# Two-stage transformer block with several attention branches and gated feed-forward

A Trainium2 kernel in Tile, and a series of changes to it. Each change is traced through the code, then its result is given.

The kernel normalises 512 token rows, runs attention and gating stages on split float32r operands, and ends in a gated feed-forward of eleven `Pair` objects, each of which forms its gate and up products from seven block products. Weights and raw tiles come in by DMA. ScalarE and VectorE (for some weight parts GpSimd) split them into a high and a low part, and in `mm3` TensorE accumulates three products per term in one of eight PSUM tiles. SBUF tiles share slots by tag, such as `k8`, `k4`, `kf` and `k2`, and a slot passes on once the last reader of its tile is done. Python-level queues decide the order in which instructions are written: `dense` generators advanced by `step`, and deferred closures run by `spend` or `flush`. The scheduler derives semaphore waits from the recorded reads and writes of the tiles.

## The inputs

The reference program's inputs, by name, type and shape:

~~~text
x: float32 [1, 512, 1024]
norm_g: float32 [1, 1024]
w_in: float32 [1, 1024, 3864]
diff_q_norm_g: float32 [1, 64]
diff_k_norm_g: float32 [1, 64]
diff_lambda_q1: float32 [1, 64]
diff_lambda_k1: float32 [1, 64]
diff_lambda_q2: float32 [1, 64]
diff_lambda_k2: float32 [1, 64]
diff_subln_g: float32 [1, 128]
nsa_q_norm_g: float32 [1, 64]
nsa_k_norm_g: float32 [1, 3, 64]
cmp_pos: float32 [1, 2, 32, 64]
cmp_w1: float32 [1, 2, 2048, 256]
cmp_b1: float32 [1, 2, 256]
cmp_w2: float32 [1, 2, 256, 64]
w_out: float32 [1, 1024, 1024]
g_mix_2: float32 [1, 1024]
w_in_2: float32 [1, 1024, 4808]
b_gate_2: float32 [1, 2048]
conv_w_2: float32 [1, 3, 512]
w_branch_a_2: float32 [1, 512, 1024]
w_branch_b_2: float32 [1, 512, 1024]
w_out_2: float32 [1, 1024, 1024]
rel_bias_2: float32 [32, 8]
g_ffn_2: float32 [1, 1024]
w_ffn_gate_2: float32 [1, 1024, 2816]
w_ffn_up_2: float32 [1, 1024, 2816]
w_ffn_down_2: float32 [1, 2816, 1024]
g_final_2: float32 [1024]
~~~

## The kernel

This version passes the check below. Parts that the changes do not touch are left out, as marked.

~~~python
import contextlib
import heapq
import math
import concourse.bass as bass
import concourse.tile as tile
from concourse import mybir
from concourse.masks import make_identity
F32 = mybir.dt.float32
F32R = mybir.dt.float32r
AF = mybir.ActivationFunctionType
OP = mybir.AluOpType
AX = mybir.AxisListType.X
P = 128
T = 512
NT = 4
D = 1024
EPS = 1e-6
NEG = -1e30
TAKEN = -3e38
D_FF = 2816
LAG1, LAG2, DEPTH, AHEAD = 12000, 4000, 8, 2
LAG = {"hid": 6000, "qr": 7500, "kr": 4000, "q": 6000, "k": 11000, "nk": 9500, "i": 6500, "h": 8000, "pc": 7500, "od": 4000, "or": 3000}
FILL = {"b": 900, "c0": 1200, "c1": 2800, "d0": 2000, "d1": 2000, "d2": 500, "d3": 100, "i": 1100, "n0": 1000, "n1": 600, "n2": 1000, "n3": 5100, "t": 1900}
WAHEAD, LOADS, DNS = 3, 6, 4000.0
RAWS = 2
KF = ("11", "21")
SEQ = "d0 d1 n0 n1 n2 d2 d3 n3"
DRAIN = True
CMPAT = 1
ORDER = "dk0 dQ0 kvc dv0 nQ0:01 nkv0:01 dz nkv1 nz nQ1 dQ1 dk1 dv1"
POOL = {"s": 3, "d": 0, "n": 1, "i": 2, "t": 3, "b": 1, "f": 1}
WARM = 24
XP = 2
SPLITS = 3000
BOTH = 0
TAIL = {"d": 1, "n": 0, "b": 2, "c": 0}
BUFS = {"k8": 13, "k4": 13, "kf": 3, "k2": 19, "kh": 4, "sm": 28}
def span(i):
    return (i + 1) * P
class Kernel:
    def __init__(self, tc, pool, psum, dram, h):
        self.tc = tc
        self.nc = tc.nc
        self.pool = pool
        self.psum = psum
        self.dram = dram
        self.h = h
        self.clock = 0.0
        self.pending = []
        self.tails = []
        self.serial = 0
        self.queue = []
        self.after = None
        self.busy = False
        self.done = set()
        self.units = []
        self.raws = {}
        self.parts = {}
        self.loaded = 0
        self.split = 0
        self.taken = 0
        self.phase = "s"
        self.credit = 0.0
        self.filling = False
    def t(self, cls, shape, dt=F32, name="w"):
        return self.pool.tile(shape, dt, name=name, tag=cls, bufs=BUFS[cls])
    def const(self, shape, name, dt=F32):
        return self.pool.tile(shape, dt, name=name, tag="c_" + name, bufs=1)
    def ps(self, shape, dt=F32, name="ps"):
        return self.psum.tile(shape, dt, name=name, tag="ps", bufs=8)
    def spend(self, ns):
# ... lines 72 to 74 left out
        self.busy = True
        while self.pending and self.pending[0][0] <= self.clock:
            fn = heapq.heappop(self.pending)[3]
            fn()
        self.busy = False
    def advance(self):
        self.spend(max(0.0, self.pending[0][0] - self.clock))
    def defer(self, ns, fn, tag=None):
        heapq.heappush(self.pending, (self.clock + ns, self.serial, tag, fn))
        self.serial += 1
    def flush(self, tag=None):
        was, self.busy = self.busy, True
        while True:
            due = [e for e in self.pending if tag is None or e[2] == tag]
            if not due:
                break
            e = min(due, key=lambda e: e[:2])
            self.pending.remove(e)
            heapq.heapify(self.pending)
            e[3]()
        self.busy = was
    def drain(self, tag=None):
        while any(tag is None or e[2] == tag for e in self.pending):
            if not self.step():
                self.advance()
    def dense(self, tag, gen):
        self.queue.append((tag, gen, self.after))
    def step(self):
        while self.queue:
            tag, gen, after = self.queue[0]
            if after is not None and after not in self.done:
                return False
            try:
                next(gen)
                return True
            except StopIteration:
                self.queue.pop(0)
                self.done.add(tag)
        return False
    def later(self, fn, keep):
        self.tails.append(fn)
        while len(self.tails) > keep:
            self.tails.pop(0)()
        return fn
    def settle(self, fn=None):
        while self.tails if fn is None else fn in self.tails:
            self.tails.pop(0)()
    def fill(self, ns):
        self.credit = min(self.credit + ns, ns + 1300)
        while self.credit > 0 and self.queue:
            self.filling = True
            went = self.step()
            self.filling = False
            if not went:
                break
    def ensure(self, *tags):
        for tag in tags:
            while tag not in self.done:
                assert self.step() or tag in self.done, tag
            self.drain(tag) if DRAIN else self.flush(tag)
    def mm(self, out, lhsT, rhs, start, stop):
        self.nc.tensor.matmul(out, lhsT, rhs, start=start, stop=stop, skip_group_check=True)
# ... lines 137 to 141 left out
    def mm3(self, out, a, b, start, stop):
        (ah, al), (bh, bl) = a, b
        self.mm(out, ah, bh, start, False)
        self.mm(out, ah, bl, False, False)
        self.mm(out, al, bh, False, stop)
    def tr(self, out, in_, ident):
        self.nc.tensor.transpose(out, in_, ident)
        self.cost = getattr(self, "cost", 0.0) + (56.0 if in_.dtype == F32R else 109.0)
    def tick(self):
        c, self.cost = getattr(self, "cost", 0.0), 0.0
        if self.filling and not self.busy:
            self.credit -= c
        self.spend(c)
    def unit(self, srcs, nk, n, cls="k4", ns=5160.0):
        self.units.append((srcs, nk, n, cls, ns))
    def _load(self):
        srcs, nk, n, cls, _ = self.units[self.loaded]
        raw = self.t(cls, [P, nk, n], F32, "raw")
        for c0, ap in srcs:
            self.nc.sync.dma_start(raw[:, :, c0:c0 + ap.shape[-1]], ap)
        self.raws[self.loaded] = raw
        self.loaded += 1
    def _split(self):
        _, nk, n, cls, _ = self.units[self.split]
        raw = self.raws.pop(self.split)
        hi = self.t(cls, [P, nk, n], F32R, "whi")
        lo = self.t(cls, [P, nk, n], F32R, "wlo")
        self.nc.scalar.copy(hi, raw)
        every = POOL[self.phase]
        (self.nc.gpsimd if every and self.split and self.split % every == 0 else self.nc.vector).tensor_tensor(
            lo, raw, hi.bitcast(F32), op=OP.subtract)
        self.parts[self.split] = (hi, lo)
        self.split += 1
    def prefetch(self, ahead):
        while self.loaded < min(max(self.taken, self.split) + ahead, len(self.units)):
            self._load()
    def take(self):
        j = self.taken
        self.taken += 1
        self.prefetch(RAWS)
        while self.split < len(self.units) and (
                self.split <= j or sum(u[4] for u in self.units[j + 1:self.split]) < SPLITS):
            if self.split >= self.loaded:
                if self.split > j:
                    break
                self._load()
            self._split()
            self.prefetch(RAWS)
        return self.parts.pop(j)
def krows(w, k0, nk, c0, n):
    return w[k0 * P:(k0 + nk) * P, c0:c0 + n].rearrange("(k p) n -> p k n", p=P)
def parts_of(total, step):
    out, k = [], 0
    while k < total:
        out.append((k, min(step, total - k)))
        k += step
    return out
def buckets():
    import numpy as np
    n = np.arange(512)
    large = 16 + (np.log(np.maximum(n, 1).astype(np.float32) / np.float32(16))
                  / np.float32(math.log(128 / 16)) * np.float32(16)).astype(np.int32)
    return np.where(n < 16, n, np.minimum(large, 31))
def build(tc, pool, psum, dram, h):
    nc = tc.nc
    K = Kernel(tc, pool, psum, dram, h)
    t, ps, defer, tick = K.t, K.ps, K.defer, K.tick
    V, A, G = nc.vector, nc.scalar, nc.gpsimd
    x = h["x"][0]
    w_in, w_out = h["w_in"][0], h["w_out"][0]
    w_in2, w_out2 = h["w_in_2"][0], h["w_out_2"][0]
    wa, wb = h["w_branch_a_2"][0], h["w_branch_b_2"][0]
    wg, wu, wd = h["w_ffn_gate_2"][0], h["w_ffn_up_2"][0], h["w_ffn_down_2"][0]
    cw1 = h["cmp_w1"][0]
    out = h["out"][0]
    class Lazy(dict):
        def __missing__(self, name):
            self[name] = MAKE[name]()
            return self[name]
    S, MAKE = Lazy(), {}
    def copy(eng, o, i):
        if eng is A:
            A.copy(o, i)
        else:
            eng.tensor_copy(o, i)
    def sm(n=8, name="s"):
        return t("sm", [P, n], F32, name)
    def f32(ap):
        return ap.bitcast(F32)
    def bcast(ap, n):
        return bass.AP(tensor=ap.tensor, offset=ap.offset, ap=[[0, P]] + list(ap.ap))
    def gen_ii(tag, lhs, w, cols, n, parts, evac, packed=True, wr=None, beside=(), cls="k4", ns=5160.0):
        for k0, nk in parts:
            srcs, c = [], 0
            for c0, m in cols:
                srcs.append((c, krows(w, (wr or 0) + k0, nk, c0, m)))
                c += m
            K.unit(srcs, nk, n, cls, ns)
            for piece in beside:
                piece.load()
        per = 2 if packed else 1
        def gen():
            banks = None
            for pi, (k0, nk) in enumerate(parts):
                wh, wl = K.take()
                if banks is None:
                    banks = [ps([P, per, n], name="acc") for _ in range(NT // per)]
                last = pi == len(parts) - 1
                for tt in range(NT):
                    a, bank = tt % per, banks[tt // per]
                    for k in range(nk):
                        K.mm3(bank[:, a, :], lhs(k0 + k, tt), (wh[:, k, :], wl[:, k, :]),
                              pi == 0 and k == 0 and a == 0, last and k == nk - 1)
                    if last and a == per - 1:
                        evac(tt - a, per, bank)
                    tick()
                    yield
                for piece in beside:
                    piece.step()
                    yield
        K.dense(tag, gen())
    def gen_i(tag, rhs, w, tiles, evac, nk=8, base=0):
# ... lines 264 to 282 left out
        K.dense(tag, gen())
    def gen_tt(tag, lhs, w, nk, evac, per=1, cls="k4"):
        blocks = parts_of(nk, per)
        for k0, n in blocks:
            K.unit([(0, krows(w[0], w[1] + k0, n, 0, D))], n, D, cls)
        def gen():
            held = [K.take() for _ in blocks]
            for tt in range(NT):
                banks = [ps([P, T], name="acc") for _ in range(2)]
                for c in range(2):
                    s = slice(c * T, (c + 1) * T)
                    for (k0, n), (wh, wl) in zip(blocks, held):
                        for k in range(n):
                            K.mm3(banks[c], lhs(k0 + k, tt), (wh[:, k, s], wl[:, k, s]),
                                  k0 + k == 0, k0 + k == nk - 1)
                    tick()
                    yield
                evac(tt, banks)
                tick()
                yield
        K.dense(tag, gen())
    def rms_rows(halves, gB, both=False):
        ss, r = sm(2), sm(1)
        xn = [t("k2", [P, T], F32, "xn") for _ in range(2)]
        for c, a in enumerate(halves):
            junk = t("k2", [P, T], F32, "junk")
            A.activation(junk, a, AF.Square, scale=1.0 / 32.0, accum_out=ss[:, c:c + 1])
        if both:
            (G if both == 2 else V).tensor_tensor(xn[1], halves[1], gB[:, T:], op=OP.mult)
        G.tensor_scalar(r, ss[:, 0:1], ss[:, 1:2], EPS, op0=OP.add, op1=OP.add)
        G.tensor_tensor(r, r, mhalf, op=OP.pow)
        V.scalar_tensor_tensor(xn[0], halves[0], r, gB[:, :T], op0=OP.mult, op1=OP.mult)
        if both:
            A.activation(xn[1], xn[1], AF.Copy, scale=r)
        else:
            V.scalar_tensor_tensor(xn[1], halves[1], r, gB[:, T:], op0=OP.mult, op1=OP.mult)
        return xn
    def new_hT():
        return [[t("k8", [P, 4, T], F32R, "hT") for _ in range(2)] for _ in range(2)]
    def put_hT(xn, tt, hT):
        for b in range(2):
            pt = ps([P, 4, P], name="pt")
            for k in range(4):
                K.tr(pt[:, k, :], xn[b][:, k * P:(k + 1) * P], identF)
            s = slice(tt * P, (tt + 1) * P)
            A.copy(hT[0][b][:, :, s], pt)
            V.tensor_sub(hT[1][b][:, :, s], pt, f32(hT[0][b][:, :, s]))
        tick()
    def lhs_of(name):
        def f(k, tt):
            a = S[name]
            if K.pending:
                K.flush((name, tt))
            s = slice(tt * P, (tt + 1) * P)
            return a[0][k // 4][:, k % 4, s], a[1][k // 4][:, k % 4, s]
        return f
    def rhs_of(name):
        def f(k):
            a = S[name]
            for tt in range(NT if K.pending else 0):
                K.flush((name, tt))
            return a[0][k // 4][:, k % 4, :], a[1][k // 4][:, k % 4, :]
        return f
    xin = [t("kf" if tt < 3 else "k4", [P, D], F32, "xt") for tt in range(NT)]
    gB1 = t("k4", [P, D], F32, "gB")
    def x_load(tt):
        for c in range(XP):
            a = slice(c * D // XP, (c + 1) * D // XP)
            (nc.scalar if tt == 1 else nc.sync).dma_start(xin[tt][:, a], x[tt * P:(tt + 1) * P, a])
    nc.scalar.dma_start(gB1, bcast(h["norm_g"][0], D))
    x_load(0)
    x_load(1)
    mhalf = K.const([P, 1], "mhalf")
    V.memset(mhalf, -0.5)
    identF = K.const([P, P], "identF")
    make_identity(nc, identF)
    warm = ps([P, P], name="warm")
    for _ in range(WARM):
        K.tr(warm, identF, identF)
    identR = K.const([P, P], "identR", F32R)
    V.tensor_copy(identR, identF)
    ones = K.const([P, 1], "ones")
    V.memset(ones, 1.0)
    S["hT"] = new_hT()
    NV = 65
    maskc = K.const([P, T], "maskc")
    DM = K.const([P, T], "DM")
    cmask = K.const([P, 4, 32], "cmask")
    rowok = K.const([P, 1], "rowok")
    qsc = K.const([P, 4, 2, 4], "qsc")
    cw2 = K.const([P, 2, 2, 64], "cw2")
    rbT = K.const([8, 32], "rbT")
    rel_rows = dram.tile([8, 640], F32, name="rel_rows")
    rel_all = dram.tile([8, P, 640], F32, name="rel_all")
    vec = K.const([P, NV], "vec")
    GD = K.const([P, 64], "GD")
    GN = K.const([P, 3, 64], "GN")
    c01 = K.const([P, 2], "c01")
    def constants():
        vrow = t("k2", [P, P], F32, "vrow")
        G.memset(vrow, 0.0)
        nc.sync.dma_start(vrow[0:16, :], h["b_gate_2"][0].rearrange("(r c) -> r c", c=P))
        nc.sync.dma_start(vrow[16:28, :], h["conv_w_2"][0].rearrange("k (r c) -> (k r) c", c=P))
        nc.sync.dma_start(vrow[28:29, :], h["diff_subln_g"])
        nc.sync.dma_start(vrow[29:33, :], h["cmp_b1"][0].rearrange("k (r c) -> (k r) c", c=P))
        nc.sync.dma_start(vrow[33:65, :], h["cmp_pos"][0].rearrange("k (r l) c -> (k r) (l c)", l=2))
        gv = t("k2", [P, 6, 64], F32, "gv")
        nc.sync.dma_start(gv[:, 0, :], bcast(h["diff_q_norm_g"][0], 64))
        nc.sync.dma_start(gv[:, 1, :], bcast(h["diff_k_norm_g"][0], 64))
        nc.sync.dma_start(gv[:, 2, :], bcast(h["nsa_q_norm_g"][0], 64))
        nc.sync.dma_start(gv[:, 3:6, :], bcast(h["nsa_k_norm_g"][0], 64))
        lmb = t("k2", [P, 4, 64], F32, "lmb")
        for c, nm in enumerate(("q1", "k1", "q2", "k2")):
            nc.sync.dma_start(lmb[:, c, :], bcast(h["diff_lambda_" + nm][0], 64))
        nc.sync.dma_start(cw2, h["cmp_w2"][0].rearrange("v (k p) d -> p v k d", p=P))
        dist = t("k2", [P, T], F32, "dist")
        G.iota(dist, pattern=[[1, T]], base=-384, channel_multiplier=-1, allow_small_or_imprecise_dtypes=True)
# ... lines 400 to 447 left out
    def cls(n):
        return "k4" if n > 4 else "k2"
    def pair_split(src, n):
        q = t(cls(n), [P, n, 2, 64], F32R, "qs")
        A.copy(q[:, :, 0, :], src)
        V.tensor_sub(q[:, :, 1, :], src, f32(q[:, :, 0, :]))
        return q
    def dup_split(kn, n):
# ... lines 456 to 460 left out
        return kh, kl
    def heads_T(src, n, t0, put, wait, tag):
        def go():
            for a in range(n):
# ... lines 465 to 469 left out
            tick()
        defer(wait, go, tag)
    def q_evac(dst, qrow, extra=None):
        def evac(t0, n, bank):
# ... lines 474 to 487 left out
    def dk_evac(u):
        def evac(t0, n, bank):
            view = bank.rearrange("p a (c d) -> p (a c) d", d=64)
            r = head_rms(view, 8)
            R = t("k2", [P, 8, 64], F32, "R")
# ... lines 493 to 503 left out
    def dv_evac(u):
        def evac(t0, n, bank):
            d = S["dV%d" % u]
            A.copy(d[:, 0, t0:t0 + 2, :], bank)
            V.tensor_sub(d[:, 1, t0:t0 + 2, :], bank, f32(d[:, 0, t0:t0 + 2, :]))
        return evac
    def ng_evac(tt, bank):
        ex = sm(24)
        A.activation(ex, bank[:, 0, 256:280], AF.Exp, scale=-1.0)
        V.tensor_scalar(ex, ex, 1.0, None, op0=OP.add)
        V.reciprocal(gates[:, tt, :], ex)
# ... lines 515 to 521 left out
    def new_PT():
        return ([t("k4", [P, 2, T], F32R, "PTa") for _ in range(2)],
                [t("k2", [P, 2, 256], F32R, "PTb") for _ in range(2)])
# ... lines 525 to 536 left out
    def pv(o, PT, vals, first, last):
        for kt in range(NT):
            b = [a[:, kt, kt * P:] for a in PT[0]] if kt < 2 else [a[:, kt - 2, (kt - 2) * P:] for a in PT[1]]
            K.mm3(o[:, kt * P:], vals(kt), b, first and kt == 0, last and kt == NT - 1)
        tick()
# ... lines 542 to 548 left out
    def fold(dst, o):
        low = t("k2", [P, T], F32, "low")
        A.copy(low[0:64], o[64:P])
        V.tensor_tensor(dst, o[0:64], low[0:64], op=OP.add)
    def scores(q, kd, kl, n):
        sc = ps([P, n], name="sc")
        K.mm(sc, q, kd[:, :n], True, False)
        K.mm(sc, q, kl[:, :n], False, True)
        return sc
    flight = [0]
    def enter():
        while flight[0] >= DEPTH:
            K.advance()
        flight[0] += 1
# ... lines 563 to 646 left out
    def z_evac(name, m0):
        def evac(m, o):
            A.copy(S[name][:, m - m0, :], o)
        return evac
    def nv_make():
        return t("k4", [P, 2, 4, P], F32R, "nV")
    def nkv_evac(g):
        MAKE["nV%d" % g] = nv_make
        def evac(t0, n, bank):
            kv = bank.rearrange("p a (b v d) -> p (a b) v d", v=2, d=64)
            r = head_rms(kv[:, :, 0, :], 4)
            R = t("k2", [P, 2, 2, 64], F32, "R")
# ... lines 659 to 674 left out
    KC = K.const([P, 64], "KC")
# ... lines 676 to 698 left out
    class Compress:
        def __init__(self, v):
            self.v, self.loaded, self.k0 = v, 0, 0
        def load(self):
            if self.loaded < 16:
                K.unit([(0, krows(cw1[self.v], self.loaded, 4, 0, 256))], 4, 256, ns=860.0)
                self.loaded += 4
        def step(self):
            k0, v = self.k0, self.v
            if k0 >= 16:
                return
            if k0 == 0:
                K.flush("cmp")
                self.bank = ps([P, 256], name="acc")
            wh, wl = K.take()
            At = S["At%d" % v]
            for k in range(4):
                a = At[:, k0 + k].rearrange("p l c -> p (l c)")
                K.mm(self.bank, a, wh[:, k, :], k0 + k == 0, False)
                K.mm(self.bank, a, wl[:, k, :], False, k0 + k == 15)
            self.k0 += 4
            if self.k0 == 16:
                H = t("k2", [P, 256], F32, "H")
                A.copy(H, self.bank)
                def go():
                    pt = ps([P, 2, P], name="pt")
                    hid = t("kh", [P, 2, 64], F32, "hid")
                    tmp = t("kh", [P, 2, 64], F32, "tmp")
                    for k in range(2):
                        K.tr(pt[:, k, :], H[:, k * P:(k + 1) * P], identF)
                    for k in range(2):
                        A.activation(tmp[:, k, :], pt[:, k, 0:64], AF.Identity,
                                     bias=vec[:, 29 + 2 * v + k:30 + 2 * v + k])
                    V.tensor_add(hid, pt[:, :, 64:P], tmp)
                    S["hid%d" % v] = hid
                    tick()
                    if v:
                        defer(LAG["hid"], cmp_finish, "hid")
                defer(LAG["hid"], go, "hid")
            tick()
    def cmp_finish():
        for v in range(2):
# ... lines 741 to 757 left out
                def go(kd=kd):
                    pk = ps([P, 64], name="pt")
                    K.tr(pk, kd[0:64].rearrange("p a d -> p (a d)"), identF[0:64, 0:64])
                    A.copy(KC, pk)
                    tick()
                defer(2500, go, "kc")
            else:
# ... lines 765 to 771 left out
                def split():
                    VB = t("k4", [P, 8, P], F32R, "VB")
                    A.copy(VB[:, :, 0:64], VBf)
                    V.tensor_sub(VB[:, :, 64:P], VBf, f32(VB[:, :, 0:64]))
                    S["VB"] = VB
                defer(5000, split, "vb")
            tick()
    def cmp_attention(g):
        st = {}
        def rows(tt):
# ... lines 782 to 801 left out
            def go():
# ... lines 803 to 806 left out
                if tt == NT - 1:
                    PC = [t("k2", [P, T], F32R, "PC") for _ in range(2)]
# ... lines 809 to 826 left out
            def close():
                second = "og" in st
                if "rows%d" % g not in K.done or second and "nz" not in K.done:
                    return defer(1000, close, "nsa")
                K.flush("pc%d" % g)
                K.flush("vb")
                for c in range(2):
                    K.mm(o, S["VB"][:, hd, :], S["PC%d" % g][c], False, c == 1)
                tick()
                if not second:
                    st["og"] = t("k2", [P, T], F32, "og")
                og = st["og"]
                fold(og[64 * e:64 * e + 64], o)
                if second:
                    G.tensor_tensor(og, og, silu("nz")[:, j, :], op=OP.mult)
                    A.copy(S["oTn"][0][:, j, :], og)
                    V.tensor_sub(S["oTn"][1][:, j, :], og, f32(S["oTn"][0][:, j, :]))
# ... lines 844 to 857 left out
                def tail(z=z, p=p, n=n, i=i, hd=hd, br=br):
                    V.reciprocal(z, z)
                    G.tensor_scalar(p[:, :n], p[:, :n], z, gates[:, i, 8 * (br + 1) + hd:8 * (br + 1) + hd + 1],
                                    op0=OP.mult, op1=OP.mult)
# ... lines 862 to 875 left out
    def oTd_split(hd):
        a = S["oTd"]
        A.copy(a[0][:, hd, :], S["dz"][:, hd, :])
        V.tensor_sub(a[1][:, hd, :], S["dz"][:, hd, :], f32(a[0][:, hd, :]))
    def X_load(src):
        a = [t("k8", [P, NT, T], F32, "X") for _ in range(2)]
        for c in range(2):
            nc.sync.dma_start(a[c], src[:, c * T:(c + 1) * T].rearrange("(a p) n -> p a n", p=P))
        return a
    x1d = dram.tile([T, D], F32, name="x1d")
    MAKE["X"] = lambda: X_load(x)
    def X_store(tt, halves):
        for c in range(2):
            nc.sync.dma_start(x1d[tt * P:(tt + 1) * P, c * T:(c + 1) * T], halves[c])
        if tt == NT - 1:
            S.pop("X")
            MAKE["X"] = lambda: X_load(x1d)
    def pair_lhs(name):
        def f(k, tt):
            s = slice(tt * P, (tt + 1) * P)
            return S[name][0][:, k, s], S[name][1][:, k, s]
        return f
    def add_X(c0):
        def evac(t0, n, bank):
            xs = S["X"][c0 // T][:, t0:t0 + n, c0 % T:c0 % T + 256]
            V.tensor_tensor(xs, bank, xs, op=OP.add)
        return evac
    def add_rows(tt, banks):
        halves = []
        for c in range(2):
            xs = S["X"][c][:, tt, :]
            V.tensor_tensor(xs, banks[c], xs, op=OP.add)
            halves.append(xs)
        return halves
    def gain(name):
        g = t("k4", [P, D], F32, "gB")
        nc.sync.dma_start(g, bcast(h[name][0] if name != "g_final_2" else h[name], D))
        return g
# ... lines 914 to 916 left out
        def evac(tt, banks):
            halves = add_rows(tt, banks)
            if store is not None:
                store(tt, halves)
            xn = rms_rows(halves, S[gname])
            defer(LAG["h"], lambda: put_hT(xn, tt, S[tag]), (tag, tt))
# ... lines 923 to 959 left out
    def bv_make():
        return t("k2", [P, 4, P], F32R, "bV")
# ... lines 962 to 1010 left out
    def gate_evac(m, o):
        sg = S["sg%d" % (m // 4)][:, m % 4, :]
        if m < 8:
            S["sig"] = A.activation(sg, o, AF.Sigmoid, bias=vec[:, m:m + 1]).ins
        else:
            A.copy(sg, o)
    def ya_evac(m, o):
        sg = S["sg%d" % (m // 4)][:, m % 4, :]
        V.tensor_tensor(sg, o, sg, op=OP.mult)
    MAKE["m"] = lambda: [[t("k8", [P, 4, T], F32R, "mg") for _ in range(2)] for _ in range(2)]
    def yb_evac(m, o):
        mg = t("k2", [P, T], F32, "mg1")
# ... lines 1023 to 1027 left out
    def rhs4(name):
        def f(k):
            return S[name][0][:, k, :], S[name][1][:, k, :]
        return f
    K.after = None
    gen_ii("idx0", h2l, w_in2, [(2176, 256), (2688, 64)], 320, thirds, i_evac(0), packed=False)
    gen_ii("idx1", h2l, w_in2, [(2432, 256), (2752, 8)], 264, thirds, i_evac(1), packed=False)
    gen_ii("bq0", h2l, w_in2, [(1536, 256), (2048, 64)], 320, thirds, bq_evac(0), packed=False)
    gen_ii("bq1", h2l, w_in2, [(1792, 256), (2112, 64)], 320, thirds, bq_evac(1), packed=False)
    gen_i("conv", h2r, w_in2, [4, 8, 0, 5, 9, 1, 6, 10, 2, 7, 11, 3], conv_evac)
    gen_i("ga", h2r, w_in2, list(range(8)), gate_evac, base=2760)
    gen_i("ya", rhs4("yc"), wa, list(range(8)), ya_evac, nk=4)
    gen_i("gb", h2r, w_in2, list(range(8, 16)), gate_evac, base=2760)
    K.after = "dsa"
    MAKE["at"] = lambda: [t("k8", [P, 4, T], F32R, "at") for _ in range(2)]
    gen_i("yb", rhs4("at"), wb, list(range(8)), yb_evac, nk=4)
    for c0 in range(0, D, 256):
        gen_ii("wo2%d" % c0, lhs_of("m"), w_out2, [(c0, 256)], 256, [(0, 4)], add_X(c0))
    m_lhs = lhs_of("m")
    gen_tt("wo2", lambda k, tt: m_lhs(k + 4, tt), (w_out2, 4), 4, lambda tt, banks: rows_evac(tt, banks))
    K.after = None
    doubles = list(range(11))
    chunks = [(0, 2)] + [(f, 4) for f in range(2, 22, 4)]
    def final_evac(tt, banks):
        halves = add_rows(tt, banks)
        o = rms_rows(halves, S["g_final_2"], True)
        for c in range(2):
            nc.sync.dma_start(out[tt * P:(tt + 1) * P, c * T:(c + 1) * T], o[c])
    def act_make():
        return [t("k8", [P, 4, T], F32R, "act") for _ in range(2)]
    for f0, nf in chunks:
        MAKE["act%d" % f0] = act_make
        lhs = pair_lhs("act%d" % f0)
        K.after = "full%d" % f0
        if f0 + nf < 22:
            for c0 in range(0, D, 256):
                gen_ii("dn%d_%d" % (f0, c0), lhs, wd, [(c0, 256)], 256, parts_of(nf, 2), add_X(c0), wr=f0,
                       cls="k2", ns=DNS)
        else:
            gen_tt("dn", lhs, (wd, f0), nf, final_evac)
    def split_of(src, eng, name, early=False):
        if early:
            both = t("k8", [P, 2, 4, 256], F32R, name + "h")
            hi, lo = both[:, 0], both[:, 1]
        else:
            hi, lo = t("k4", [P, 4, 256], F32R, name + "h"), t("k4", [P, 4, 256], F32R, name + "l")
        A.copy(hi, src)
        eng.tensor_tensor(lo, src, f32(hi), op=OP.subtract)
        return hi, lo
    class Pair:
        def __init__(self, d):
            self.d, self.w, self.b, self.raw = d, {}, {}, None
            self.prepared = 0
        def fetch(self, nm):
            r = t("kf" if nm in KF else "k4", [P, 4, 256], F32, "raw")
            nc.sync.dma_start(r, krows(wg if nm[1] == "1" else wu, 4 * (nm[0] == "2"), 4, self.d * 256, 256))
            return r
        def load(self):
            if self.raw is None:
                self.raw = {nm: self.fetch(nm) for nm in ("11", "21", "12", "22")}
        def begin(self):
            for n, nm in (("1", "11"), ("2", "21")):
                self.w[n] = split_of(self.fetch(nm), V, "w", self.d != 1)
            self.prepared = 2
        def prepare(self, upto):
            steps = ("1", "2", "6", "5", "7", "4", "3")
            if self.prepared > upto:
                return
            self.load()
            R = self.raw
            while self.prepared <= upto and self.prepared < 7:
                n = steps[self.prepared]
                if n == "1":
                    src = R["11"]
                elif n == "2":
                    src = R["21"]
                elif n == "6":
                    self.t1, self.t2 = [t("k4", [P, 4, 256], F32, "sum") for _ in range(2)]
                    V.tensor_tensor(self.t1, R["12"], R["11"], op=OP.subtract)
                    V.tensor_tensor(self.t2, R["22"], self.t1, op=OP.subtract)
                    src = self.t2
                elif n == "5":
                    src = self.t1
                elif n == "7":
                    V.tensor_tensor(R["12"], R["12"], R["22"], op=OP.subtract)
                    src = R["12"]
                elif n == "4":
                    V.tensor_tensor(R["21"], R["21"], self.t2, op=OP.subtract)
                    src = R["21"]
                else:
                    src = R["22"]
                self.w[n] = split_of(src, V, "w")
                self.prepared += 1
        def product(self, n, bank, first):
            wh, wl = self.w.pop(n)
            a = S["hA" + {"1": "11", "2": "12", "3": "S4", "4": "22", "5": "S1", "6": "S2", "7": "S3"}[n]]
            for f in range(2):
                for k in range(4):
                    s = slice(f * P, (f + 1) * P)
                    K.mm3(bank[:, f, :], (wh[:, k, s], wl[:, k, s]), (a[:, 0, k, :], a[:, 1, k, :]),
                          first and f == 0 and k == 0, True)
            tick()
        def keep(self, bank):
            s = t("k2", [P, 2, 256], F32, "part")
            A.copy(s, bank)
            return s
        def add(self, bank, part):
            s = t("k2", [P, 2, 256], F32, "gu")
            V.tensor_tensor(s, bank, part, op=OP.add)
            return s
        def close(self, c, gate, up):
            f0 = next(a for a, n in chunks if a <= 2 * self.d < a + n)
            act, r = S["act%d" % f0], 2 * self.d - f0
            sg = gate if c == 0 else t("k2", [P, 2, 256], F32, "sl")
            A.activation(sg, gate, AF.Silu)
            V.tensor_tensor(sg, up, sg, op=OP.mult)
            hi, lo = [a[:, r:r + 2, c * 256:(c + 1) * 256] for a in act]
            A.copy(hi, sg)
            V.tensor_sub(lo, sg, f32(hi))
        def step(self, n):
            b = self.b
            if n in "125":
                b[n] = ps([P, 2, 256], name="acc")
                self.product(n, b[n], True)
            if n == "1":
                self.p1 = self.keep(b["1"])
            elif n == "2":
                self.gate0 = self.add(b["2"], self.p1)
            elif n == "6":
                self.product(n, b["1"], False)
                self.u2 = self.keep(b["1"])
            elif n == "7":
                self.product(n, b["1"], False)
                u3 = self.keep(b["1"])
                self.up1 = self.add(b["5"], u3)
            elif n == "4":
                self.product(n, b["1"], False)
                self.close(1, b["1"], self.up1)
            elif n == "3":
                self.product(n, b["5"], False)
                self.close(0, self.gate0, self.add(b["5"], self.u2))
    for nm in ("11", "12", "22", "S1", "S2", "S3", "S4"):
        MAKE["hA" + nm] = lambda: t("k8", [P, 2, 4, 256], F32R, "hA")
    rows3, sums3 = {}, {}
    pairs = [Pair(d) for d in doubles]
    def put_hA(tt):
        xn, c = rows3[tt], tt % 2
        if tt < 2:
            blocks = [("11", xn[0]), ("12", xn[1])]
        else:
            s = sums3[tt]
            blocks = [("S2", s[1]), ("S1", s[0]), ("S3", s[2]), ("22", xn[1]), ("S4", s[3])]
        for nm, src in blocks:
            pt = ps([P, 4, P], name="pt")
            for k in range(4):
                K.tr(pt[:, k, :], src[:, k * P:(k + 1) * P], identF)
            hi, lo = [S["hA" + nm][:, a, :, c * P:(c + 1) * P] for a in range(2)]
            A.copy(hi, pt)
            V.tensor_sub(lo, pt, f32(hi))
            tick()
    def rows_evac(tt, banks):
        rows3[tt] = rms_rows(add_rows(tt, banks), S["g_ffn_2"])
        defer(LAG["h"] if tt < 2 else 1e9, lambda: put_hA(tt), ("h3", tt))
        if tt < 2:
            for p in ((0, 2), (1,))[tt]:
                pairs[p].begin()
        else:
            xn, x0 = rows3[tt], rows3[tt - 2]
            s = sums3[tt] = [t("k2", [P, T], F32, "xs") for _ in range(4)]
            V.tensor_tensor(s[0], xn[0], xn[1], op=OP.add)
            V.tensor_tensor(s[1], s[0], x0[0], op=OP.subtract)
            V.tensor_tensor(s[2], xn[0], x0[0], op=OP.subtract)
            V.tensor_tensor(s[3], x0[1], s[1], op=OP.subtract)
    def feed_forward():
        plan = [(0, "1"), (0, "2"), (2, "1"), (2, "2"), (1, "1"), (1, "2"), (0, "6"), (0, "5"), (0, "7"), (1, "6"),
                (0, "4"), (0, "3"), (1, "5"), (1, "7"), (1, "4"), (1, "3")]
        for d in doubles[2:]:
            plan += [(d, n) for n in "2657"[d == 2:]] + ([(d + 1, "1")] if d + 1 < 11 else []) + [(d, "4"), (d, "3")]
        need = [(d, "1265743".index(n)) for d, n in plan]
        start, lead = plan.index((0, "3")) + 1, plan.index((2, "3")) + 1
        due = [0.0] * start + [16.0 * (j + 1 - start) / (lead - start) for j in range(start, lead)]
        due += [16.0 + 16.0 * (j + 1 - lead) / 7 for j in range(lead, len(plan))]
        for tt in range(2):
            K.flush(("h3", tt))
        went = 0
        for j, (d, n) in enumerate(plan):
            for tt, at in ((2, 4), (3, 6)):
                if j == at:
                    K.flush(("h3", tt))
            for a in range(j, min(j + WAHEAD, len(plan))):
                pairs[need[a][0]].prepare(need[a][1])
            for a in range(j, min(j + LOADS, len(plan))) if j > 1 else ():
                if not (plan[a][0] == 2 and plan[a][1] in "12"):
                    pairs[plan[a][0]].load()
            if n not in "12":
                for tt in range(2, NT):
                    K.flush(("h3", tt))
            pairs[d].step(n)
            if n == "3":
                K.done.update("full%d" % f0 for f0, nf in chunks if f0 + nf == 2 * d + 2 and d < 10)
            while went < int(due[j] + 1e-6) and K.step():
                went += 1
        K.done.add("full18")
    K.prefetch(1)
    x_load(2)
    K.prefetch(2)
    x_load(3)
    K.prefetch(3)
    for tt in range(NT):
        halves = [xin[tt][:, 0:T], xin[tt][:, T:D]]
        xn = rms_rows(halves, gB1, BOTH)
        if tt == 0:
            K._split()
        put_hT(xn, tt, S["hT"])
        if tt:
            K.step()
    constants()
    K.ensure("dQ0", "dk0")
    def compressed(g):
        if g == 0:
            K.ensure(*[b.split(":")[0] for b in ORDER.split() if ":" in b])
            K.drain("hid")
            K.drain("kc")
        rows = cmp_attention(g)
        for tt in range(NT):
            rows(tt)
            K.fill(FILL["c%d" % g])
        K.done.add("rows%d" % g)
    needs = {"d0": ("dQ0", "dk0"), "d2": ("dQ1", "dk1"), "n0": ("nQ0", "nkv0"), "n2": ("nQ1", "nkv1")}
    jobs = SEQ.split()
    left = [job for job in jobs if job[0] == early]
    for job in jobs:
        kind, c = job[0], int(job[1])
        K.ensure(*needs.get(job, ()))
        K.phase = kind
        if kind == "d":
            diff_head(c, FILL[job])
        else:
            nsa_pair(c, FILL[job], None if c % 2 else lambda: compressed(c // 2))
        if kind == early:
            left.remove(job)
        elif left == []:
            left = None
            K.ensure(early + "z")
            if early == "d":
                K.ensure("dv1")
            K.flush(ends[early][0])
            K.done.add(ends[early][0])
    K.drain()
    K.done.add(ends[final][0])
    K.ensure("wo")
    def index_scores(i, fill):
# ... lines 1280 to 1313 left out
    def dsa_head(hd, fill):
# ... lines 1315 to 1325 left out
        for i in range(NT):
# ... lines 1327 to 1334 left out
            def tail(z=z, p=p, n=n):
                V.reciprocal(z, z)
                G.tensor_scalar(p[:, :n], p[:, :n], z, 1.0, op0=OP.mult, op1=OP.mult)
            K.later(tail, TAIL["b"])
            def go(i=i, p=p, tail=tail):
# ... lines 1340 to 1343 left out
                probs_T(p, i, st["PT"])
                if i == NT - 1:
                    defer(LAG2, finish)
            defer(LAG1, go)
            tick()
            K.fill(fill)
    K.phase = "i"
    K.ensure("idx0", "idx1")
    relative_rows()
    for i in range(1, NT):
        S["acc%d" % i] = index_scores(i, FILL["i"])
    K.ensure("bq0", "bq1")
    K.phase = "t"
    for i in range(1, NT):
        top_mask(i, S.pop("acc%d" % i), FILL["t"])
    K.ensure("ga", "ya")
# ... lines 1360 to 1366 left out
    with tc.issue_after(S["last"]):
        for m in range(8, 16):
            sg = S["sg%d" % (m // 4)][:, m % 4, :]
            A.activation(sg, sg, AF.Sigmoid, bias=vec[:, m:m + 1])
    K.done.add("dsa")
    K.phase = "f"
    K.ensure("wo2")
    feed_forward()
    K.ensure("dn")
NAMES = [
    "x", "norm_g", "w_in", "diff_q_norm_g", "diff_k_norm_g", "diff_lambda_q1", "diff_lambda_k1", "diff_lambda_q2",
    "diff_lambda_k2", "diff_subln_g", "nsa_q_norm_g", "nsa_k_norm_g", "cmp_pos", "cmp_w1", "cmp_b1", "cmp_w2",
    "w_out", "g_mix_2", "w_in_2", "b_gate_2", "conv_w_2", "w_branch_a_2", "w_branch_b_2", "w_out_2", "rel_bias_2",
    "g_ffn_2", "w_ffn_gate_2", "w_ffn_up_2", "w_ffn_down_2", "g_final_2",
]
def emit(tc, h, stage="all"):
    with tc.tile_pool(name="sb", bufs=1) as pool, \
            tc.tile_pool(name="ps", bufs=1, space=bass.MemoryType.PSUM) as psum, \
            tc.tile_pool(name="dr", bufs=1, space=bass.MemoryType.DRAM) as dram, \
            contextlib.nullcontext():
        build(tc, pool, psum, dram, h)
def kernel(**inputs):
    import numpy as np
    import concourse.bacc as bacc
    from concourse.bass_utils import run_bass_kernel_spmd
    nc = bacc.Bacc("TRN2", target_bir_lowering=False, num_devices=1, dynamic_dma_scratch_size=4096)
    arrays, h = {}, {}
    for name in NAMES:
        a = np.ascontiguousarray(inputs[name])
        arrays["in_" + name] = a
        h[name] = nc.dram_tensor("in_" + name, a.shape, mybir.dt.from_np(a.dtype), kind="ExternalInput").ap()
    h["out"] = nc.dram_tensor("out_0", (1, T, D), F32, kind="ExternalOutput").ap()
    with tile.TileContext(nc, schedule_with_timeline_sim=True) as tc:
        emit(tc, h)
    r = run_bass_kernel_spmd(nc, [arrays], core_ids=[0])
    return r.results[0]["out_0"]
~~~

## The check

Each version is built for the chip and then run in the instruction-level simulator with its race detector on. The run must end, and the outputs must be finite and agree with the reference within bounds. A version can fail by a data race (a PSUM bank conflict among them), a semaphore race, a deadlock, NaN or inf, wrong values, a read of memory that it has not written, or a refusal by the build. The simulator fills memory that was never written with NaN and refuses most reads of bytes that still belong to an earlier tile. Tile gives a tile its slot at its first write; tiles of one tag take their slots in the order in which the code first writes them, while other ready work may be reordered; a deadlock over slots is found when the kernel is built.

## Change 1, to the kernel above

~~~diff
--- before.py
+++ after.py
@@ -1087,12 +1087,10 @@
                 self.raw = {nm: self.fetch(nm) for nm in ("11", "21", "12", "22")}
         def begin(self):
             for n, nm in (("1", "11"), ("2", "21")):
-                self.w[n] = split_of(self.fetch(nm), V, "w", self.d != 1)
+                self.w[n] = split_of(self.fetch(nm), V, "w", self.d == 0)
             self.prepared = 2
         def prepare(self, upto):
             steps = ("1", "2", "6", "5", "7", "4", "3")
-            if self.prepared > upto:
-                return
             self.load()
             R = self.raw
             while self.prepared <= upto and self.prepared < 7:
@@ -1189,8 +1187,7 @@
         rows3[tt] = rms_rows(add_rows(tt, banks), S["g_ffn_2"])
         defer(LAG["h"] if tt < 2 else 1e9, lambda: put_hA(tt), ("h3", tt))
         if tt < 2:
-            for p in ((0, 2), (1,))[tt]:
-                pairs[p].begin()
+            pairs[tt].begin()
         else:
             xn, x0 = rows3[tt], rows3[tt - 2]
             s = sums3[tt] = [t("k2", [P, T], F32, "xs") for _ in range(4)]
@@ -1199,10 +1196,10 @@
             V.tensor_tensor(s[2], xn[0], x0[0], op=OP.subtract)
             V.tensor_tensor(s[3], x0[1], s[1], op=OP.subtract)
     def feed_forward():
-        plan = [(0, "1"), (0, "2"), (2, "1"), (2, "2"), (1, "1"), (1, "2"), (0, "6"), (0, "5"), (0, "7"), (1, "6"),
-                (0, "4"), (0, "3"), (1, "5"), (1, "7"), (1, "4"), (1, "3")]
+        plan = [(0, "1"), (0, "2"), (1, "1"), (1, "2"), (0, "6"), (0, "5"), (0, "7"), (1, "6"), (0, "4"), (0, "3"),
+                (1, "5"), (1, "7"), (2, "1"), (1, "4"), (1, "3")]
         for d in doubles[2:]:
-            plan += [(d, n) for n in "2657"[d == 2:]] + ([(d + 1, "1")] if d + 1 < 11 else []) + [(d, "4"), (d, "3")]
+            plan += [(d, n) for n in "2657"] + ([(d + 1, "1")] if d + 1 < 11 else []) + [(d, "4"), (d, "3")]
         need = [(d, "1265743".index(n)) for d, n in plan]
         start, lead = plan.index((0, "3")) + 1, plan.index((2, "3")) + 1
         due = [0.0] * start + [16.0 * (j + 1 - start) / (lead - start) for j in range(start, lead)]
@@ -1211,14 +1208,13 @@
             K.flush(("h3", tt))
         went = 0
         for j, (d, n) in enumerate(plan):
-            for tt, at in ((2, 4), (3, 6)):
+            for tt, at in ((2, 2), (3, 4)):
                 if j == at:
                     K.flush(("h3", tt))
             for a in range(j, min(j + WAHEAD, len(plan))):
                 pairs[need[a][0]].prepare(need[a][1])
             for a in range(j, min(j + LOADS, len(plan))) if j > 1 else ():
-                if not (plan[a][0] == 2 and plan[a][1] in "12"):
-                    pairs[plan[a][0]].load()
+                pairs[plan[a][0]].load()
             if n not in "12":
                 for tt in range(2, NT):
                     K.flush(("h3", tt))
~~~

The change begins only pairs 0 and 1 early, moves pair 2 later in `plan`, makes `prepare` always load, and flushes `put_hA(2)` and `put_hA(3)` sooner. Two things are to be checked: whether the `kf` and `k4` tiles from `begin` and `load` are released in their first-write order, and whether `k8` can hold the `hA` tiles beside pair 0's early halves.

`begin` fetches four `kf` raws, each last read by the subtract in its own `split_of`, so none of the four holds a `kf` slot after that. At `j = 0`, `prepare` loads pair 0 and then, through entry 2, pair 1. Pair 0's "11" and "21" and pair 1's "11" fill the 3 `kf` slots. Pair 1's "21" waits for pair 0's "11", last read by the `self.t1` subtract for `(0, "6")`, which reads pair 0's raws only. Before that `t1`, `k4` holds pair 1's four splits and two raws of each pair, 8 tiles; `t1`, `t2` and the split make 12 of 13. Pair 2 loads at `j = 7`, after pair 1's `t1` (`j = 5`) and pair 0's "4" split (`j = 6`) have each released a `kf` raw.

In `k8`, `X` has 2 tiles, the seven `hA` blocks 7 and pair 0's early halves 2, which is 11 of 13. The `mg` tiles end with the `wo2` matmuls. `act0` first appears in `close` at entry 8, after pair 0's halves were consumed at entries 0 and 1.

Verdict: it passes the check.

Result: the version passed the check.

## Change 2, to the kernel above

~~~diff
--- before.py
+++ after.py
@@ -1189,8 +1189,7 @@
         rows3[tt] = rms_rows(add_rows(tt, banks), S["g_ffn_2"])
         defer(LAG["h"] if tt < 2 else 1e9, lambda: put_hA(tt), ("h3", tt))
         if tt < 2:
-            for p in ((0, 2), (1,))[tt]:
-                pairs[p].begin()
+            pairs[tt].begin()
         else:
             xn, x0 = rows3[tt], rows3[tt - 2]
             s = sums3[tt] = [t("k2", [P, T], F32, "xs") for _ in range(4)]
~~~

The change makes `rows_evac` begin pair 0 and pair 1 only, leaving pair 2 to `prepare` while `plan` stays as it was. Two things are to be checked: whether pair 2's raw `kf` tiles can be released without waiting on later loads of pairs 0 and 1, and whether 13 `k4` slots hold the early splits of pairs 1 and 2 beside their raws.

Pairs 0 and 1 have `prepared = 2` from `begin`, so `prepare` returns for them, but entry 2 of `plan` is `(2, "1")` and pair 2 stands at 0. At `j = 0` its `self.load()` puts "11" and "21" into `kf`. They are last read at steps "6" and "4", and `(2, "6")` is entry 16. At `j = 2` the load loop reaches entry 4: pair 1's "11" takes the third slot and its "21" waits. Pair 0's "11" comes after it in `kf`.

Pair 1's "11" leaves after pair 1's `self.t1` subtract. That `t1` is a `k4` tile first written after pair 0's `t1`, made at `j = 4`, which reads pair 0's "11". So pair 1's "21" waits for pair 1's `t1`, that for pair 0's `t1`, that for pair 0's "11", and that for pair 1's "21". Pair 2's `t1` is later still.

The `k4` count does not decide: splits and raws ask for 14 slots, one more than there are, and the products of entries 2 to 5 then free eight without any new `kf` tile. The build ends in a deadlock on `kf`.

Verdict: it deadlocks.

Result: the version deadlocked.

~~~text
DeadlockException: Deadlock detected!
Tile raw_8655 (needed by I-8656, InstDMACopy from kernel.py::1083) is waiting for a slot of tag 'kf' of pool 'sb' (bufs=3); all of that tag's slots are held by raw_8583, raw_8585, raw_8653.
If the tiles on a line above must be live at the same time, raise bufs= for their tag or give some of them another tag.
  line 1398, in kernel: with tile.TileContext(nc, schedule_with_timeline_sim=True) as tc:
~~~

## Change 3, on top of change 1

~~~diff
--- before.py
+++ after.py
@@ -23,7 +23,6 @@
 FILL = {"b": 900, "c0": 1200, "c1": 2800, "d0": 2000, "d1": 2000, "d2": 500, "d3": 100, "i": 1100, "n0": 1000, "n1": 600, "n2": 1000, "n3": 5100, "t": 1900}
 WAHEAD, LOADS, DNS = 3, 6, 4000.0
 RAWS = 2
-KF = ("11", "21")
 SEQ = "d0 d1 n0 n1 n2 d2 d3 n3"
 DRAIN = True
 CMPAT = 1
@@ -34,7 +33,7 @@
 SPLITS = 3000
 BOTH = 0
 TAIL = {"d": 1, "n": 0, "b": 2, "c": 0}
-BUFS = {"k8": 13, "k4": 13, "kf": 3, "k2": 19, "kh": 4, "sm": 28}
+BUFS = {"k8": 13, "k4": 16, "k2": 19, "kh": 4, "sm": 28}
 def span(i):
     return (i + 1) * P
 class Kernel:
@@ -168,7 +167,7 @@
         lo = self.t(cls, [P, nk, n], F32R, "wlo")
         self.nc.scalar.copy(hi, raw)
         every = POOL[self.phase]
-        (self.nc.gpsimd if every and self.split and self.split % every == 0 else self.nc.vector).tensor_tensor(
+        (self.nc.gpsimd if every and self.split % every == 0 else self.nc.vector).tensor_tensor(
             lo, raw, hi.bitcast(F32), op=OP.subtract)
         self.parts[self.split] = (hi, lo)
         self.split += 1
@@ -343,14 +342,14 @@
                 K.flush((name, tt))
             return a[0][k // 4][:, k % 4, :], a[1][k // 4][:, k % 4, :]
         return f
-    xin = [t("kf" if tt < 3 else "k4", [P, D], F32, "xt") for tt in range(NT)]
+    xin = [t("k4", [P, D], F32, "xt") for _ in range(NT)]
     gB1 = t("k4", [P, D], F32, "gB")
     def x_load(tt):
         for c in range(XP):
             a = slice(c * D // XP, (c + 1) * D // XP)
-            (nc.scalar if tt == 1 else nc.sync).dma_start(xin[tt][:, a], x[tt * P:(tt + 1) * P, a])
-    nc.scalar.dma_start(gB1, bcast(h["norm_g"][0], D))
+            nc.sync.dma_start(xin[tt][:, a], x[tt * P:(tt + 1) * P, a])
     x_load(0)
+    nc.sync.dma_start(gB1, bcast(h["norm_g"][0], D))
     x_load(1)
     mhalf = K.const([P, 1], "mhalf")
     V.memset(mhalf, -0.5)
@@ -1079,7 +1078,7 @@
             self.d, self.w, self.b, self.raw = d, {}, {}, None
             self.prepared = 0
         def fetch(self, nm):
-            r = t("kf" if nm in KF else "k4", [P, 4, 256], F32, "raw")
+            r = t("k4", [P, 4, 256], F32, "raw")
             nc.sync.dma_start(r, krows(wg if nm[1] == "1" else wu, 4 * (nm[0] == "2"), 4, self.d * 256, 256))
             return r
         def load(self):
@@ -1208,12 +1207,9 @@
             K.flush(("h3", tt))
         went = 0
         for j, (d, n) in enumerate(plan):
-            for tt, at in ((2, 2), (3, 4)):
-                if j == at:
-                    K.flush(("h3", tt))
             for a in range(j, min(j + WAHEAD, len(plan))):
                 pairs[need[a][0]].prepare(need[a][1])
-            for a in range(j, min(j + LOADS, len(plan))) if j > 1 else ():
+            for a in range(j, min(j + LOADS, len(plan))):
                 pairs[plan[a][0]].load()
             if n not in "12":
                 for tt in range(2, NT):
~~~

The change merges `kf` into a 16-slot `k4`, puts the opening loads on sync, lets GpSimd make split 0, and drops the early `h3` flushes and the `j > 1` limit on loading. Two things are to be checked: whether `k4` tiles are released in their first-write order across `xin`, weights and pair raws, and whether `put_hA` writes each `hA` block before `product` reads it.

The opening first writes in `k4` are `xin[0]`, `gB1`, `xin[1]`, then raws alternating with `xin[2]` and `xin[3]`: at most 8 tiles, and split 0 makes 10 of 16. GpSimd makes that low part from `raw` and `hi`, both in SBUF. In `feed_forward`, `prepare` at `j = 0` already loads pairs 0 and 1, and entries 0 to 6 belong to them, so dropping `j > 1` adds no load. Pair 1's four early splits and eight raws are 12; `t1`, `t2` and the "6" split make 16. The "5" split takes slots of pair 0's "11", last read by the `t1` subtract, and of pair 1's "1" halves, read by entry 2. Neither reader needs a later `k4` tile. At `j = 5`, pair 1's `t1`, `t2` and split bring at most 15.

Entries 0 to 3 are products "1" and "2", which read `hA11` and `hA12`; `put_hA(0)` and `put_hA(1)` are flushed before the loop. Entry 4 is `(0, "6")`, and `if n not in "12"` flushes both remaining closures before `pairs[d].step(n)`. They write both 128-column halves of the other five blocks.

Verdict: it passes the check.

Result: the version passed the check.

## Change 4, on top of change 3

~~~diff
--- before.py
+++ after.py
@@ -23,6 +23,7 @@
 FILL = {"b": 900, "c0": 1200, "c1": 2800, "d0": 2000, "d1": 2000, "d2": 500, "d3": 100, "i": 1100, "n0": 1000, "n1": 600, "n2": 1000, "n3": 5100, "t": 1900}
 WAHEAD, LOADS, DNS = 3, 6, 4000.0
 RAWS = 2
+KF = ("11", "21", "12", "22")
 SEQ = "d0 d1 n0 n1 n2 d2 d3 n3"
 DRAIN = True
 CMPAT = 1
@@ -33,7 +34,7 @@
 SPLITS = 3000
 BOTH = 0
 TAIL = {"d": 1, "n": 0, "b": 2, "c": 0}
-BUFS = {"k8": 13, "k4": 16, "k2": 19, "kh": 4, "sm": 28}
+BUFS = {"k8": 13, "k4": 13, "kf": 3, "k2": 19, "kh": 4, "sm": 28}
 def span(i):
     return (i + 1) * P
 class Kernel:
@@ -1078,7 +1079,7 @@
             self.d, self.w, self.b, self.raw = d, {}, {}, None
             self.prepared = 0
         def fetch(self, nm):
-            r = t("k4", [P, 4, 256], F32, "raw")
+            r = t("kf" if nm in KF else "k4", [P, 4, 256], F32, "raw")
             nc.sync.dma_start(r, krows(wg if nm[1] == "1" else wu, 4 * (nm[0] == "2"), 4, self.d * 256, 256))
             return r
         def load(self):
@@ -1207,9 +1208,12 @@
             K.flush(("h3", tt))
         went = 0
         for j, (d, n) in enumerate(plan):
+            for tt, at in ((2, 2), (3, 4)):
+                if j == at:
+                    K.flush(("h3", tt))
             for a in range(j, min(j + WAHEAD, len(plan))):
                 pairs[need[a][0]].prepare(need[a][1])
-            for a in range(j, min(j + LOADS, len(plan))):
+            for a in range(j, min(j + LOADS, len(plan))) if j > 1 else ():
                 pairs[plan[a][0]].load()
             if n not in "12":
                 for tt in range(2, NT):
~~~

The change puts all four raw tiles of each `Pair` in a three-slot `kf`, cuts `k4` to 13, and restores the early `h3` flushes and the `j > 1` limit. Two things are to be checked: whether 13 `k4` slots suffice for `xin`, `gB1` and the weight splits, and whether `kf` slots can pass from pair 0 to pair 1 in the order `prepare` uses them.

The opening uses four `xin` tiles, `gB1`, at most three raws and two split tiles, 10 of 13 `k4` slots. Later `wo2` holds eight weight parts, its gain row one and pair 1's early splits four, which is 13. Pair raws no longer use `k4`, so it suffices.

In `kf` the order at `j = 0` is pair 0's "11", "21", "12", "22", then pair 1's. The first three fill the slots. Pair 0's `t1` subtract releases "11", so "22" enters; the "7" split releases "12", so pair 1's "11" enters. Now pair 0's "21" and "22" and pair 1's "11" hold all three, and pair 1's "21" waits.

Pair 0's "21" is last read by the "4" split, whose `k4` tiles `prepare` makes at `j = 6`; "22" is read by the later "3" split. At `j = 5`, `prepare` made pair 1's `t1`, so in `k4` that tile is written first. It reads pair 1's "12", which stands in `kf` behind pair 1's "21". The same subtract is what would release pair 1's "11". No slot can come free, and the build deadlocks.

Verdict: it deadlocks.

Result: the version deadlocked.

~~~text
DeadlockException: Deadlock detected!
Tile raw_8593 (needed by I-8594, InstDMACopy from kernel.py::1083) is waiting for a slot of tag 'kf' of pool 'sb' (bufs=3); all of that tag's slots are held by raw_8585, raw_8589, raw_8591.
If the tiles on a line above must be live at the same time, raise bufs= for their tag or give some of them another tag.
  line 1395, in kernel: with tile.TileContext(nc, schedule_with_timeline_sim=True) as tc:
~~~

## Change 5, to the kernel above

~~~diff
--- before.py
+++ after.py
@@ -1211,14 +1211,13 @@
             K.flush(("h3", tt))
         went = 0
         for j, (d, n) in enumerate(plan):
-            for tt, at in ((2, 4), (3, 6)):
+            for tt, at in ((2, 2), (3, 4)):
                 if j == at:
                     K.flush(("h3", tt))
             for a in range(j, min(j + WAHEAD, len(plan))):
                 pairs[need[a][0]].prepare(need[a][1])
             for a in range(j, min(j + LOADS, len(plan))) if j > 1 else ():
-                if not (plan[a][0] == 2 and plan[a][1] in "12"):
-                    pairs[plan[a][0]].load()
+                pairs[plan[a][0]].load()
             if n not in "12":
                 for tt in range(2, NT):
                     K.flush(("h3", tt))
~~~

The change flushes `put_hA(2)` and `put_hA(3)` two plan entries earlier and lets the load-ahead loop call `load` for pair 2's early products too. Two things are to be checked: whether `k8` has room for the five new `hA` tiles beside the early splits still held, and whether pair 2's raws, now loaded first, leave `kf` slots for pairs 1 and 0.

At `j = 2`, `put_hA(2)` writes five new `hA` tiles. In `k8` they stand beside two `X` tiles, `hA11`, `hA12` and the early halves of pairs 0 and 2, four tiles. That is 13 of 13 even if no early half has been consumed, and the `mg` tiles end with the `wo2` matmuls. The room is there.

All three pairs were begun, so `prepare` returns at `j = 0` to 2 and loads nothing. The load loop at `j = 2` covers entries 2 to 7 and now starts with pair 2. Pair 2's "11" and "21" take two of three `kf` slots; they are last read at steps "6" and "4", entries 16 and 20. Pair 1's "11" takes the third, its "21" waits, and pair 0's raws follow in the tag.

Pair 1's "11" leaves with pair 1's `t1` subtract, prepared at `j = 7`. In `k4` that tile comes after pair 0's `t1`, prepared at `j = 4`, which reads pair 0's "11". That raw cannot be written before pair 1's "21", which is still waiting. The circle is closed and the build deadlocks on `kf`.

Verdict: it deadlocks.

Result: the version deadlocked.

~~~text
DeadlockException: Deadlock detected!
Tile raw_8697 (needed by I-8698, InstDMACopy from kernel.py::1083) is waiting for a slot of tag 'kf' of pool 'sb' (bufs=3); all of that tag's slots are held by raw_8687, raw_8689, raw_8695.
If the tiles on a line above must be live at the same time, raise bufs= for their tag or give some of them another tag.
  line 1398, in kernel: with tile.TileContext(nc, schedule_with_timeline_sim=True) as tc:
~~~

## Change 6, on top of change 3

~~~diff
--- before.py
+++ after.py
@@ -33,7 +33,7 @@
 SPLITS = 3000
 BOTH = 0
 TAIL = {"d": 1, "n": 0, "b": 2, "c": 0}
-BUFS = {"k8": 13, "k4": 16, "k2": 19, "kh": 4, "sm": 28}
+BUFS = {"k8": 13, "k4": 13, "k2": 19, "kh": 4, "sm": 28}
 def span(i):
     return (i + 1) * P
 class Kernel:
@@ -1057,19 +1057,14 @@
     for f0, nf in chunks:
         MAKE["act%d" % f0] = act_make
         lhs = pair_lhs("act%d" % f0)
-        K.after = "full%d" % f0
         if f0 + nf < 22:
             for c0 in range(0, D, 256):
                 gen_ii("dn%d_%d" % (f0, c0), lhs, wd, [(c0, 256)], 256, parts_of(nf, 2), add_X(c0), wr=f0,
                        cls="k2", ns=DNS)
         else:
             gen_tt("dn", lhs, (wd, f0), nf, final_evac)
-    def split_of(src, eng, name, early=False):
-        if early:
-            both = t("k8", [P, 2, 4, 256], F32R, name + "h")
-            hi, lo = both[:, 0], both[:, 1]
-        else:
-            hi, lo = t("k4", [P, 4, 256], F32R, name + "h"), t("k4", [P, 4, 256], F32R, name + "l")
+    def split_of(src, eng, name):
+        hi, lo = t("k4", [P, 4, 256], F32R, name + "h"), t("k4", [P, 4, 256], F32R, name + "l")
         A.copy(hi, src)
         eng.tensor_tensor(lo, src, f32(hi), op=OP.subtract)
         return hi, lo
@@ -1077,17 +1072,12 @@
         def __init__(self, d):
             self.d, self.w, self.b, self.raw = d, {}, {}, None
             self.prepared = 0
-        def fetch(self, nm):
-            r = t("k4", [P, 4, 256], F32, "raw")
-            nc.sync.dma_start(r, krows(wg if nm[1] == "1" else wu, 4 * (nm[0] == "2"), 4, self.d * 256, 256))
-            return r
         def load(self):
             if self.raw is None:
-                self.raw = {nm: self.fetch(nm) for nm in ("11", "21", "12", "22")}
-        def begin(self):
-            for n, nm in (("1", "11"), ("2", "21")):
-                self.w[n] = split_of(self.fetch(nm), V, "w", self.d == 0)
-            self.prepared = 2
+                self.raw = {}
+                for nm, w, k0 in (("11", wg, 0), ("21", wg, 4), ("12", wu, 0), ("22", wu, 4)):
+                    r = self.raw[nm] = t("k4", [P, 4, 256], F32, "raw")
+                    nc.sync.dma_start(r, krows(w, k0, 4, self.d * 256, 256))
         def prepare(self, upto):
             steps = ("1", "2", "6", "5", "7", "4", "3")
             self.load()
@@ -1165,14 +1155,18 @@
                 self.close(0, self.gate0, self.add(b["5"], self.u2))
     for nm in ("11", "12", "22", "S1", "S2", "S3", "S4"):
         MAKE["hA" + nm] = lambda: t("k8", [P, 2, 4, 256], F32R, "hA")
-    rows3, sums3 = {}, {}
-    pairs = [Pair(d) for d in doubles]
+    rows3 = {}
     def put_hA(tt):
         xn, c = rows3[tt], tt % 2
         if tt < 2:
             blocks = [("11", xn[0]), ("12", xn[1])]
         else:
-            s = sums3[tt]
+            x0 = rows3[c]
+            s = [t("k2", [P, T], F32, "xs") for _ in range(4)]
+            V.tensor_tensor(s[0], xn[0], xn[1], op=OP.add)
+            V.tensor_tensor(s[1], s[0], x0[0], op=OP.subtract)
+            V.tensor_tensor(s[2], xn[0], x0[0], op=OP.subtract)
+            V.tensor_tensor(s[3], x0[1], s[1], op=OP.subtract)
             blocks = [("S2", s[1]), ("S1", s[0]), ("S3", s[2]), ("22", xn[1]), ("S4", s[3])]
         for nm, src in blocks:
             pt = ps([P, 4, P], name="pt")
@@ -1184,17 +1178,9 @@
             tick()
     def rows_evac(tt, banks):
         rows3[tt] = rms_rows(add_rows(tt, banks), S["g_ffn_2"])
-        defer(LAG["h"] if tt < 2 else 1e9, lambda: put_hA(tt), ("h3", tt))
-        if tt < 2:
-            pairs[tt].begin()
-        else:
-            xn, x0 = rows3[tt], rows3[tt - 2]
-            s = sums3[tt] = [t("k2", [P, T], F32, "xs") for _ in range(4)]
-            V.tensor_tensor(s[0], xn[0], xn[1], op=OP.add)
-            V.tensor_tensor(s[1], s[0], x0[0], op=OP.subtract)
-            V.tensor_tensor(s[2], xn[0], x0[0], op=OP.subtract)
-            V.tensor_tensor(s[3], x0[1], s[1], op=OP.subtract)
+        defer(LAG["h"], lambda: put_hA(tt), ("h3", tt))
     def feed_forward():
+        pairs = [Pair(d) for d in doubles]
         plan = [(0, "1"), (0, "2"), (1, "1"), (1, "2"), (0, "6"), (0, "5"), (0, "7"), (1, "6"), (0, "4"), (0, "3"),
                 (1, "5"), (1, "7"), (2, "1"), (1, "4"), (1, "3")]
         for d in doubles[2:]:
@@ -1203,6 +1189,7 @@
         start, lead = plan.index((0, "3")) + 1, plan.index((2, "3")) + 1
         due = [0.0] * start + [16.0 * (j + 1 - start) / (lead - start) for j in range(start, lead)]
         due += [16.0 + 16.0 * (j + 1 - lead) / 7 for j in range(lead, len(plan))]
+        pairs[0].load()
         for tt in range(2):
             K.flush(("h3", tt))
         went = 0
@@ -1215,11 +1202,9 @@
                 for tt in range(2, NT):
                     K.flush(("h3", tt))
             pairs[d].step(n)
-            if n == "3":
-                K.done.update("full%d" % f0 for f0, nf in chunks if f0 + nf == 2 * d + 2 and d < 10)
-            while went < int(due[j] + 1e-6) and K.step():
+            while went < int(due[j] + 1e-6) and K.queue[0][0] != "dn":
+                assert K.step()
                 went += 1
-        K.done.add("full18")
     K.prefetch(1)
     x_load(2)
     K.prefetch(2)
@@ -1381,7 +1366,7 @@
     import numpy as np
     import concourse.bacc as bacc
     from concourse.bass_utils import run_bass_kernel_spmd
-    nc = bacc.Bacc("TRN2", target_bir_lowering=False, num_devices=1, dynamic_dma_scratch_size=4096)
+    nc = bacc.Bacc("TRN2", target_bir_lowering=False, num_devices=1)
     arrays, h = {}, {}
     for name in NAMES:
         a = np.ascontiguousarray(inputs[name])
~~~

The change removes `begin` and the `full` gates, forms the `xs` sums in `put_hA`, cuts `k4` to 13 and uses the default DMA scratch size. Two things are to be checked: whether `step` enters each `dn` generator only after `close` has written the `act` tiles it reads, and whether 13 `k4` slots serve the raws, sums and splits in first-write order.

`K.ensure("wo2")` calls `step` until `wo2` is in `done`. When a generator ends, `step` pops it and its `while self.queue` loop goes on to the next entry in the same call. That entry is `dn0_0`. With the `K.after = "full%d" % f0` line gone, its `after` is the earlier `None`, so `next(gen)` runs, before `feed_forward()` is called. `gen` takes the weights and issues `K.mm3` with `pair_lhs("act0")`. `S["act0"]` does not exist, so `act_make` creates two `k8` tiles and the matmuls read them at once.

Their first writes stand in `close`, first reached by `(0, "4")` at entry 8. A read earlier in the code gets no wait on a later write. The matmuls therefore read `act` bytes that still belong to an earlier `k8` tile, such as `mg`, which `wo2` has just used. A chip would multiply those stale bytes.

The 13 `k4` slots hold: pair 0's four raws and four split tiles and pair 1's four raws are 12, and pair 1's first split continues once product `(0, "1")` frees two. The read of `act0` is the fault.

Verdict: it reads memory that it has not written, or goes out of bounds.

Result: the version read memory that it had not written, or went out of bounds.

~~~text
RuntimeError: Attempt to read data for sbuf tensor act_8553 (id: 1347) accessed memory that's potentially conflicting with
  - mg_7943 (line 65, 
~~~
